# A change to a kernel

A Trainium2 kernel in Tile for eight cores. Each change is traced through the code before it is run; then its result is given, and at the end why.

## The inputs

From the reference program:

~~~python
D_MODEL = 2048
BATCH = 1
SEQ = 256
DEPTH = 2
N_EVEN = (DEPTH + 1) // 2
N_ODD = DEPTH // 2
A_KEY = 128
A_VAL = 128
A_HEADS = D_MODEL // A_VAL
A_KDIM = A_HEADS * A_KEY
A_WIDTH = A_HEADS * A_VAL
A_CHUNK = 64
A_F_MIN = 1e-6
B_HEAD_DIM = 64
B_WIDTH = D_MODEL
B_HEADS = B_WIDTH // B_HEAD_DIM
B_GROUPS = 4
B_STATE = 128
B_CONV = 4
B_CHUNK = 128
B_CONV_CH = B_WIDTH + 2 * B_GROUPS * B_STATE
EVEN_IN_SIZES = (A_KDIM, A_KDIM, A_WIDTH, A_WIDTH, B_WIDTH, B_CONV_CH, B_HEADS)
EVEN_IN = sum(EVEN_IN_SIZES)
EVEN_MIX = A_WIDTH + B_WIDTH
C_WIDTH = D_MODEL
C_KERNEL = 31
FFN_HIDDEN = -(-8 * D_MODEL // (3 * 256)) * 256
RMS_EPS = 1e-6
LN_EPS = 1e-5
kernel_name = 'hgrn2_mamba2_conformer_hybrid'
~~~

The reference program's inputs, by name, type and shape, before any split over the cores:

~~~text
x: bfloat16 [1, 256, 2048]
mix_pre_g: bfloat16 [2, 2048]
mix_post_g: bfloat16 [2, 2048]
ffn_pre_g: bfloat16 [2, 2048]
ffn_post_g: bfloat16 [2, 2048]
hgrn_lb_logits: bfloat16 [1, 2048]
even_w_in: bfloat16 [1, 2048, 13344]
hgrn_norm_g: bfloat16 [1, 2048]
ssd_conv_w: bfloat16 [1, 4, 3072]
ssd_conv_b: bfloat16 [1, 3072]
ssd_dt_bias: bfloat16 [1, 32]
ssd_a_log: bfloat16 [1, 32]
ssd_d: bfloat16 [1, 32]
ssd_norm_g: bfloat16 [1, 2048]
even_w_out: bfloat16 [1, 4096, 2048]
conf_w1: bfloat16 [1, 2048, 4096]
conf_b1: bfloat16 [1, 4096]
conf_dw_w: bfloat16 [1, 31, 2048]
conf_dw_b: bfloat16 [1, 2048]
conf_ln_g: bfloat16 [1, 2048]
conf_ln_b: bfloat16 [1, 2048]
conf_w2: bfloat16 [1, 2048, 2048]
conf_b2: bfloat16 [1, 2048]
ffn_w_gate: bfloat16 [2, 2048, 5632]
ffn_w_up: bfloat16 [2, 2048, 5632]
ffn_w_down: bfloat16 [2, 5632, 2048]
~~~

## The kernel

This version passes the check below. Parts that the changes do not touch are left out, as marked.

~~~python
import numpy as np
import ml_dtypes
import concourse.bass as bass
from concourse import mybir
BF = mybir.dt.bfloat16
F32 = mybir.dt.float32
I32 = mybir.dt.int32
I16 = mybir.dt.int16
ALU = mybir.AluOpType
ACT = mybir.ActivationFunctionType
GROUPS = [list(range(8))]
ALL8 = ("core_a", "core_b", "hbm")
LEVELS = (4, 8, 16, 32, 64, 128)
def input_shard_spec():
    return {
# ... lines 16 to 25 left out
        "ssd_dt_bias": (None, ALL8),
        "ssd_a_log": (None, ALL8),
        "ssd_d": (None, ALL8),
    }
def const_table():
    cols = {}
    parts = []
    at = 0
    def put(name, arr):
        nonlocal at
        cols[name] = (at, arr.shape[1])
        parts.append(arr.astype(np.float32).astype(ml_dtypes.bfloat16))
        at += arr.shape[1]
    i = np.arange(128)
    s, t = i[:, None], i[None, :]
    put("ident", (s == t))
    put("tri", (s <= t))
    put("sel", (s % 16 == i[None, :16]))
    put("m4", (s // 4 == t // 4) & (s <= t))
    for b in LEVELS[1:]:
        put("m%d" % b, (s // b == t // b) & (s % b < b // 2) & (t % b >= b // 2))
    return np.ascontiguousarray(np.concatenate(parts, axis=1)), cols
def kernel(tc, ins, outs):
    nc = tc.nc
    out = outs[0]
    ins = {n: v[tuple([slice(None)] * len(v.shape))] for n, v in ins.items()}
    pid = nc.partition_id()
    ctab, ccol = const_table()
    cdram = nc.inline_tensor(ctab, name="ctab")
    pair = np.zeros((8, 8), np.float32)
    for c in range(8):
        pair[c, (c // 2) * 2:(c // 2) * 2 + 2] = 1.0 / 512
    pdram = nc.inline_tensor(pair, name="pairtab")
    from contextlib import ExitStack
    es = ExitStack()
    with es:
        cp = es.enter_context(tc.sbuf_pool(name="const", bufs=1))
        wp = es.enter_context(tc.sbuf_pool(name="weights", bufs=13))
        ap_ = es.enter_context(tc.sbuf_pool(name="acts", bufs=1))
        st = es.enter_context(tc.sbuf_pool(name="small", bufs=2))
        pm = es.enter_context(tc.psum_pool(name="pmm", bufs=5))
        ps = es.enter_context(tc.psum_pool(name="psm", bufs=3))
        V, S, G, T, SY = nc.vector, nc.scalar, nc.gpsimd, nc.tensor, nc.sync
        def mmt(name="mm"):
            return pm.tile([128, 512], F32, name=name, tag="mm")
        def smt(name="sm"):
# ... lines 72 to 98 stand in the diff
            if dtype == F32:
                w = w.bitcast(F32)
            o, at = [], 0
            for n in sizes:
                o.append(w[:, at:at + n])
                at += n
            return o
        xt = wtile()[:].rearrange("p (a d) -> p a d", a=2)
        xv = ins["x"][0].rearrange("(a p) d -> p a d", p=128)
        for a in range(2):
            SY.dma_start(out=xt[:, a, :], in_=xv[:, a, :])
        cst = cp.tile([128, ctab.shape[1]], BF, name="cst")
        S.dma_start(out=cst[:], in_=cdram[:, :])
# ... lines 112 to 119 stand in the diff
            v = w[:].rearrange("p (k c) -> p k c", k=16)
            for k in range(0, 16, 8):
                SY.dma_start(out=v[:, k:k + 8, :width], in_=w_in[:, k:k + 8, bass.ds(base + pid * (step or width), width)])
            return v
        wf = load_in(2048, 256)
# ... lines 125 to 137 stand in the diff
        r_at = 0
        def prow(name, ap, n):
            nonlocal r_at
# ... lines 141 to 152 stand in the diff
        prow("b1g", ins["conf_b1"][0:1, bass.ds(2048 + pid * 256, 256)].rearrange("a (c p) -> (a c) p", p=128), 2)
        prow("lng", ins["conf_ln_g"].rearrange("a (c p) -> (a c) p", p=128), 2)
        prow("lnb", ins["conf_ln_b"].rearrange("a (c p) -> (a c) p", p=128), 2)
# ... lines 156 to 167 stand in the diff
        G.dma_start(out=psel[:], in_=pdram[bass.ds(pid, 1), :].broadcast_to([128, 8]))
        xo = wtile()[0:32, 0:2048]
        for a in range(2):
            G.dma_start(out=xo[16 * a:16 * a + 16, :], in_=ins["x"][0, bass.ds(pid * 16 + 128 * a, 16), :])
        wv = load_in(4096, 256)
        wz = load_in(8192, 256)
        wgt = load_in(6144, 256)
        wo_d = ins["even_w_out"][0]
        wo = []
        for j in range(2):
            w = wtile()[:].rearrange("p (k c) -> p k c", k=2)
            SY.dma_start(out=w, in_=wo_d[bass.ds(2048 * j + pid * 256, 256), :].rearrange("(k p) c -> p k c", p=128))
            wo.append(w)
        def load_ffn(l):
            g = ins["ffn_w_gate"][l].rearrange("(k p) c -> p k c", p=128)
            u = ins["ffn_w_up"][l].rearrange("(k p) c -> p k c", p=128)
            gu = []
            for j in range(2):
                pr = []
                for src in (g, u):
                    w = wtile()[:].rearrange("p (k c) -> p k c", k=16)
                    SY.dma_start(out=w, in_=src[:, :, j * 256:(j + 1) * 256])
                    pr.append(w)
                for c in range(2):
                    gu.append((pr[0][:, :, c * 128:(c + 1) * 128], pr[1][:, :, c * 128:(c + 1) * 128]))
            w = wtile()[:].rearrange("p (k c) -> p k c", k=16)
            SY.dma_start(out=w[:, :, 0:128], in_=g[:, :, 512:640])
            SY.dma_start(out=w[:, :, 128:256], in_=u[:, :, 512:640])
            gu.append((w[:, :, 0:128], w[:, :, 128:256]))
            w = wtile()[:].rearrange("p (k c) -> p k c", k=16)
            SY.dma_start(out=w[:, :, 0:64], in_=g[:, :, 640:704])
            SY.dma_start(out=w[:, :, 64:128], in_=u[:, :, 640:704])
            gu.append((w[:, :, 0:128], None))
            dn = []
            d = ins["ffn_w_down"][l]
            for j in range(2):
                w = wtile()[:].rearrange("p (k c) -> p k c", k=2)
                SY.dma_start(out=w, in_=d[j * 256:(j + 1) * 256, :].rearrange("(k p) c -> p k c", p=128))
                dn += [w[:, 0, :], w[:, 1, :]]
            w = wtile()[:].rearrange("p (k c) -> p k c", k=2)
            SY.dma_start(out=w[:, 0, :], in_=d[512:640, :])
            SY.dma_start(out=w[0:64, 1, :], in_=d[640:704, :])
            dn += [w[:, 0, :], w[0:64, 1, :]]
            return gu, dn
        idb = C("ident")
        selb = C("sel")
        trif = cp.tile([128, 128], F32, name="trif")
        V.tensor_copy(trif[:], C("tri"))
        onesM = cp.tile([128, 128], BF, name="onesM")
        V.memset(onesM[:], 1.0 / 2048)
        ones1 = cp.tile([128, 128], F32, name="ones1")
        V.memset(ones1[:], 1.0)
        onesb = cp.tile([1, 128], BF, name="onesb")
        V.memset(onesb[:], 1.0)
        u0T = wtile()[:].rearrange("p (k t) -> p k t", k=16)
        ss0 = st.tile([128, 2], F32, name="ss0")
# ... lines 224 to 250 stand in the diff
            T.transpose(tp[:, c, 0:5], stC[:, c * 128:(c + 1) * 128], idb[0:5, 0:5])
        V.tensor_copy(pC[:], tp[:, :, 0:5])
        def gvec(which, l):
# ... lines 254 to 278 stand in the diff
                T.matmul(pdt[:, a * 4:a * 4 + 4], lhsT=u0T[:, k, a * 128:(a + 1) * 128], rhs=wdt[:, k, :], start=(k == 0), stop=(k == 15))
        pq = mmt("pq")
# ... lines 281 to 297 stand in the diff
        dabs = st.tile([128, 8], F32, name="dabs")
# ... lines 299 to 310 stand in the diff
        T.matmul(pcs[:, 4:8], lhsT=trif[:], rhs=da[:, 1, :], start=False, stop=True)
        csT = cp.tile([128, 2, 4], F32, name="csT")
        V.tensor_copy(csT[:].rearrange("p a h -> p (a h)"), pcs[:, 0:8])
        L, Gm, XQ, XK = scratch(BF, [1536, 1536, 512, 512])
        L = L.rearrange("p (h c) -> p h c", h=4)
        Gm = Gm.rearrange("p (h c) -> p h c", h=4)
        for hd in range(4):
            pd = smt("pd")
            l0 = da[:, 0, hd:hd + 1].broadcast_to([128, 128])
            l1 = da[:, 1, hd:hd + 1].broadcast_to([128, 128])
            T.matmul(pd[:, 0:128], lhsT=l0, rhs=trif[:], start=True, stop=True)
            T.matmul(pd[:, 128:256], lhsT=l0, rhs=ones1[:, 0:128], start=True, stop=False)
            T.matmul(pd[:, 128:256], lhsT=l1, rhs=trif[:], start=False, stop=True)
            Dm = st.tile([128, 384], F32, name="Dm")
# ... lines 325 to 401 stand in the diff
            if b == 4:
# ... lines 403 to 408 stand in the diff
        T.matmul(pcb[:, 256:384], lhsT=BT[:, 128:256], rhs=CT[:, 128:256], start=True, stop=True)
        CB = ap_.tile([128, 384], BF, name="CB")
        V.tensor_tensor(CB[:, 0:128], pcb[:, 0:128], C("tri"), ALU.mult)
        V.tensor_copy(CB[:, 128:256], pcb[:, 128:256])
        V.tensor_tensor(CB[:, 256:384], pcb[:, 256:384], C("tri"), ALU.mult)
        V.tensor_tensor(Gm[:], L[:], CB[:].unsqueeze(1).broadcast_to([128, 4, 384]), ALU.mult)
        yz, osb, xx = scratch(F32, [512, 512, 1024])
        yz = yz.rearrange("p (a c) -> p a c", a=2)
        osb = osb.rearrange("p (a c) -> p a c", a=2)
        xx = xx.bitcast(BF)
        mixT = xx[:, 0:1024].rearrange("p (c t) -> p c t", c=4)
        xtok = xx[:, 1024:1536].rearrange("p (a c) -> p a c", a=2)
        xdt = xx[:, 1536:2048].rearrange("p (a c) -> p a c", a=2)
        for a in range(2):
            tpx = ps.tile([128, 2, 128], BF, name="tpx", tag="sm")
            for c in range(2):
                T.transpose(tpx[:, c, :], xbc[:, c, a * 128:(a + 1) * 128], idb[:])
# ... lines 426 to 431 stand in the diff
            for hd in range(4):
                o_ = py[:, hd * 64:(hd + 1) * 64]
                if a == 0:
                    T.matmul(o_, lhsT=Gm[:, hd, 0:128], rhs=xdt[:, 0, hd * 64:(hd + 1) * 64], start=True, stop=True)
                else:
                    T.matmul(o_, lhsT=Gm[:, hd, 128:256], rhs=xdt[:, 0, hd * 64:(hd + 1) * 64], start=True, stop=False)
                    T.matmul(o_, lhsT=Gm[:, hd, 256:384], rhs=xdt[:, 1, hd * 64:(hd + 1) * 64], start=False, stop=True)
            yd = st.tile([128, 256], F32, name="yd")
            V.tensor_tensor(yd[:].rearrange("p (h c) -> p h c", h=4), xtok[:, a, :].rearrange("p (h c) -> p h c", h=4),
                            dsk[:].unsqueeze(2).broadcast_to([128, 4, 64]), ALU.mult)
            V.tensor_tensor(yd[:], yd[:], py[:, 0:256], ALU.add)
            V.tensor_tensor(yz[:, a, :], yd[:], zs[:, a, :], ALU.mult)
            jk = st.tile([128, 256], F32, name="jk")
            S.activation(jk[:], yz[:, a, :], ACT.Square, accum_out=yss[:, a:a + 1])
        yall = cp.tile([128, 8, 2], F32, name="yall")
        def gather(dst, src, pattern="R p f -> S p R f"):
            with tc.collective(replica_groups=GROUPS, shared_outs=[dst], sems=1) as cc:
                (recv,) = cc.sems
                inc = cc.remote_dma_broadcast_einops(dst, src, remote_sem=recv, repeat=pattern)
                cc.wait_inc(recv, inc, acquire=[dst])
        gather(yall[:], yss[:])
        yms = st.tile([128, 2], F32, name="yms")
        ysel = st.tile([128, 8, 2], F32, name="ysel")
        V.tensor_tensor(ysel[:], yall[:], psel[:].unsqueeze(2).broadcast_to([128, 8, 2]), ALU.mult)
        V.tensor_reduce(yms[:], ysel[:].rearrange("p r a -> p a r"), mybir.AxisListType.X, ALU.add)
        yr = st.tile([128, 2], F32, name="yr")
        rsqrt(yr[:], yms[:], 2, 1e-6)
        def out_rows(lhs_of, rhs_list, nk, half, evac=("v", "s")):
            snd = ap_.tile([128, 2048], BF, name="snd", tag="snd", bufs=2)
            for n in range(4):
                po = mmt("po")
                for k in range(nk):
                    T.matmul(po[:], lhsT=lhs_of(k), rhs=rhs_list[k][:, n * 512:(n + 1) * 512], start=(k == 0), stop=(k == nk - 1))
                if n % 2:
                    V.tensor_copy(snd[:, n * 512:(n + 1) * 512], po[:])
                else:
                    S.copy(snd[:, n * 512:(n + 1) * 512], po[:])
            return snd
        def exchange(snd, half, l, which_post, which_pre, l_pre, bias=None, final=False):
            rx = ap_.tile([128, 2048], BF, name="rx", tag="rx", bufs=2)
            with tc.collective(replica_groups=GROUPS, shared_outs=[rx[:]], sems=1) as cc:
                (recv,) = cc.sems
                inc = cc.remote_dma_broadcast_einops(rx[:], snd[:], remote_sem=recv, rearrange="R (S p) f -> S (R p) f")
                cc.wait_inc(recv, inc, acquire=[rx[:]])
            mt = ps.tile([128, 16, 16], F32, name="mt", tag="sm")
            for k in range(16):
                T.matmul(mt[:, k, :], lhsT=rx[:, k * 128:(k + 1) * 128], rhs=selb[:], start=True, stop=True)
            m = mt[:]
            if bias is not None:
                mb = st.tile([128, 16, 16], F32, name="mb")
                V.tensor_tensor(mb[:], mt[:], bias.unsqueeze(2).broadcast_to([128, 16, 16]), ALU.add)
                m = mb[:]
            def meansq(src):
                sq = st.tile([128, 16, 16], BF, name="sq")
                S.activation(sq[:], src, ACT.Square)
                ssp = ps.tile([128, 16], F32, name="ssp", tag="sm")
                for k in range(16):
                    T.matmul(ssp[:], lhsT=onesM[:], rhs=sq[:, k, :], start=(k == 0), stop=(k == 15))
                return ssp
            def bc(r):
                return r[:].unsqueeze(1).broadcast_to([128, 16, 16])
            ssp = meansq(m)
            t1 = st.tile([128, 16, 16], F32, name="t1")
            V.tensor_tensor(t1[:], m, gvec(which_post, l).unsqueeze(2).broadcast_to([128, 16, 16]), ALU.mult)
            r = st.tile([128, 16], F32, name="rr")
            rsqrt(r[:], ssp[:], 16, 1e-6)
            V.tensor_tensor(t1[:], t1[:], bc(r), ALU.mult)
            hh = h[:, half, :, :]
            V.tensor_tensor(hh, hh, t1[:], ALU.add)
            u = st.tile([128, 16, 16], BF, name="u")
            if final:
                V.tensor_copy(u[:], hh)
            else:
                ssp = meansq(hh)
                hg = st.tile([128, 16, 16], F32, name="hg")
                V.tensor_tensor(hg[:], hh, gvec(which_pre, l_pre).unsqueeze(2).broadcast_to([128, 16, 16]), ALU.mult)
                r2 = st.tile([128, 16], F32, name="rr2")
                rsqrt(r2[:], ssp[:], 16, 1e-6)
                V.tensor_tensor(u[:], hg[:], bc(r2), ALU.mult)
# ... lines 511 to 516 stand in the diff
        for a in range(2):
            po = smt("poh")
            for hd in range(2):
                o_ = po[:, hd * 128:(hd + 1) * 128]
                if a == 0:
                    T.matmul(o_, lhsT=Sd[:, hd, 0, :], rhs=vtok[:, 0, hd * 128:(hd + 1) * 128], start=True, stop=True)
                else:
                    T.matmul(o_, lhsT=S01[:, hd, :], rhs=vtok[:, 0, hd * 128:(hd + 1) * 128], start=True, stop=False)
                    T.matmul(o_, lhsT=Sd[:, hd, 1, :], rhs=vtok[:, 1, hd * 128:(hd + 1) * 128], start=False, stop=True)
            for hd in range(2):
# ... lines 527 to 534 stand in the diff
                V.scalar_tensor_tensor(on[:, hd * 128:(hd + 1) * 128], osb[:, a, hd * 128:(hd + 1) * 128], onr[:, a * 2 + hd:a * 2 + hd + 1],
                                       gs[:, a, hd * 128:(hd + 1) * 128], ALU.mult, ALU.mult)
            V.tensor_scalar(on[:, 256:512], yz[:, a, :], yr[:, a:a + 1], None, ALU.mult)
            tpo = ps.tile([128, 4, 128], BF, name="tpo", tag="sm")
            for c in range(4):
                T.transpose(tpo[:, c, :], on[:, c * 128:(c + 1) * 128], idb[:])
            for c in range(4):
# ... lines 542 to 547 stand in the diff
                wg, wu = gu[j]
                pg_ = mmt("pgu")
                for i, w in enumerate((wg, wu)):
                    if w is None:
                        continue
# ... lines 553 to 567 stand in the diff
            w = wtile()[:].rearrange("p (k c) -> p k c", k=16)
            SY.dma_start(out=w, in_=w1d[:, :, bass.ds(2048 * j + pid * 256, 256)])
            w1.append(w)
# ... lines 571 to 578 stand in the diff
        lall = cp.tile([128, 2, 8, 2], F32, name="lall")
        for a in range(2):
            ut = uts[a]
            for c in range(2):
                pw = mmt("pw1")
                for j in range(2):
# ... lines 585 to 592 stand in the diff
                o_ = pcv[:, c * 128:(c + 1) * 128]
                T.matmul(o_, lhsT=onesb[:], rhs=dwb[:, c * 128:(c + 1) * 128], start=True, stop=False)
                for k in range(31):
                    T.matmul(o_, lhsT=cpad[:, c, a * 128 + k:a * 128 + k + 128], rhs=ddiag[:, k * 2 + c, :], start=False, stop=(k == 30))
            y = st.tile([128, 256], F32, name="yc")
            S.activation(y[:], pcv[:, 0:256], ACT.Identity, accum_out=lst[:, a, 0:1])
            jk = st.tile([128, 256], F32, name="jk")
            S.activation(jk[:], pcv[:, 0:256], ACT.Square, accum_out=lst[:, a, 1:2])
            gather(lall[:, a, :, :], lst[:, a, :])
            ls = st.tile([128, 2], F32, name="ls")
            V.tensor_reduce(ls[:], lall[:, a, :, :].rearrange("p r s -> p s r"), mybir.AxisListType.X, ALU.add)
            V.tensor_scalar(ls[:], ls[:], 1.0 / 2048, None, ALU.mult)
            var = st.tile([128, 1], F32, name="var")
            V.tensor_tensor(var[:], ls[:, 0:1], ls[:, 0:1], ALU.mult)
            V.tensor_tensor(var[:], ls[:, 1:2], var[:], ALU.subtract)
            V.tensor_scalar(var[:], var[:], 0.0, None, ALU.max)
            lr = st.tile([128, 1], F32, name="lr")
            rsqrt(lr[:], var[:], 1, 1e-5)
            yn = st.tile([128, 256], BF, name="yn")
            V.tensor_scalar(yn[:], y[:], ls[:, 0:1], lr[:], ALU.subtract, ALU.mult)
            tpc = ps.tile([128, 2, 128], BF, name="tpc", tag="sm")
# ... lines 614 to 620 stand in the diff
            snd = ffn(a, uts[a], gu1, dn1)
            hf = exchange(snd, a, 1, 3, None, None, final=True)
            fin = ap_.tile([128, 2048], BF, name="fin", tag="snd", bufs=2)
            hc = wtile()[:, 0:2048].rearrange("p (k r t) -> p k r t", k=16, r=8)
            V.tensor_copy(hc[:, 0:8].rearrange("p k r t -> p r k t"), hf[:, :, 0:8, :])
            G.tensor_copy(hc[:, 8:16].rearrange("p k r t -> p r k t"), hf[:, :, 8:16, :])
            hcf = hc[:].rearrange("p k r t -> p k (r t)")
            for q in range(2):
                tpf = pm.tile([128, 8, 128], BF, name="tpf", tag="mm")
                for k in range(8):
                    T.transpose(tpf[:, k, :], hcf[:, q * 8 + k, :], idb[:])
                if q:
                    V.tensor_copy(fin[:, q * 1024:(q + 1) * 1024], tpf[:].rearrange("p k t -> p (k t)"))
                else:
                    S.copy(fin[:, q * 1024:(q + 1) * 1024], tpf[:].rearrange("p k t -> p (k t)"))
            SY.dma_start(out=out[0, a * 128:(a + 1) * 128, :], in_=fin[:])
~~~

## The check

Each version is built for the chip and then run in the instruction-level simulator with its race detector on. The run must end, and the outputs must be finite and agree with the reference within bounds. A version can fail by a data race, a semaphore race, a deadlock, NaN or inf, wrong values, a read of memory that it has not written, or a refusal by the build. The simulator fills memory that was never written with NaN and refuses most reads of bytes that still belong to an earlier tile. Tile gives a tile its slot at its first write; tiles of one tag take their slots in the order in which the code first writes them, while other ready work may be reordered; a deadlock over slots is found when the kernel is built. The race detector takes semaphore waits and drains, with what follows from them, as order. Queue order serves between TensorE's matmuls and transposes, except in the row-tile case below; on another engine it does not order a compute instruction's write after an earlier compute instruction's read, whatever the distance. It also counts as data races, when nothing orders them, two engines on one PSUM bank and 32-partition quadrant, reads included; two matmuls from different row tiles of one tiling mode into one bank and quadrant; and two Pool instructions in which different Q7 cores both read or both write the same 16 partitions, the cores being counted from each operand's start partition. A wait on an engine's compute instruction covers its earlier compute instructions. Most reads of SBUF or PSUM bytes last written under another tensor's name are refused, padding included.

## Change 1, to the kernel above

~~~diff
--- before.py
+++ after.py
@@ -72,27 +72,15 @@
             return ps.tile([128, 512], F32, name=name, tag="sm")
         def wtile():
             return wp.tile([128, 4096], BF, name="w", tag="w")
-        def rsqrt(dst, ms, n, eps):
+        def rsqrt(dst, ms, n, eps, scale=1.0):
             x = st.tile([128, n], F32, name="rx_x", tag="rs_x%d" % n)
-            V.tensor_scalar(x[:], ms, eps, None, ALU.add)
-            yi = st.tile([128, n], I32, name="rx_i", tag="rs_i%d" % n)
-            V.tensor_scalar(yi[:], x[:].bitcast(I32), 1, None, ALU.logical_shift_right)
-            yj = st.tile([128, n], I32, name="rx_j", tag="rs_j%d" % n)
-            V.tensor_scalar(yj[:], yi[:], -1.0, 1597463007.0, ALU.mult, ALU.add)
-            y = yj[:].bitcast(F32)
-            xh = st.tile([128, n], F32, name="rx_h", tag="rs_h%d" % n)
-            V.tensor_scalar(xh[:], x[:], -0.5, None, ALU.mult)
-            for it in range(3):
-                a = st.tile([128, n], F32, name="rx_a", tag="rs_a%d" % n)
-                V.tensor_tensor(a[:], y, y, ALU.mult)
-                b = st.tile([128, n], F32, name="rx_b", tag="rs_b%d" % n)
-                V.tensor_tensor(b[:], a[:], xh[:], ALU.mult)
-                if it == 2:
-                    V.scalar_tensor_tensor(dst, b[:], 1.5, y, ALU.add, ALU.mult)
-                else:
-                    y2 = st.tile([128, n], F32, name="rx_y", tag="rs_y%d" % n)
-                    V.scalar_tensor_tensor(y2[:], b[:], 1.5, y, ALU.add, ALU.mult)
-                    y = y2[:]
+            S.activation(x[:], ms, ACT.Ln, bias=eps_ap[eps], scale=scale)
+            S.activation(dst, x[:], ACT.Exp, scale=-0.5)
+        eps_ap = {}
+        for e_ in (1e-6, 1e-5):
+            t_ = cp.tile([128, 1], F32, name="eps")
+            V.memset(t_[:], e_)
+            eps_ap[e_] = t_[:]
         S.preload_act_table_set("natural_log_exp_and_others")
         def scratch(dtype, sizes):
             w = wtile()[:]
@@ -112,8 +100,9 @@
         def C(name):
             a, n = ccol[name]
             return cst[:, a:a + n]
-        gpre0 = ap_.tile([128, 2048], BF, name="gpre0", tag="snd", bufs=2)
-        S.dma_start(out=gpre0[:], in_=ins["mix_pre_g"][0:1, :].broadcast_to([128, 2048]))
+        stA = cp.tile([128, 128], BF, name="stA")
+        for i, nm in enumerate(("mix_pre_g", "mix_post_g", "ffn_pre_g", "ffn_post_g")):
+            S.dma_start(out=stA[32 * i:32 * i + 32, :], in_=ins[nm].rearrange("l (k p) -> (l k) p", p=128))
         w_in = ins["even_w_in"][0].rearrange("(k p) c -> p k c", p=128)
         def load_in(base, width, step=None):
             w = wtile()
@@ -125,13 +114,22 @@
         wdt = cp.tile([128, 16, 4], BF, name="wdt")
         SY.dma_start(out=wdt[:], in_=w_in[:, :, bass.ds(13312 + pid * 4, 4)])
         wq = load_in(0, 256)
-        wxs = load_in(10240, 256)
         wbc = wtile()[:].rearrange("p (k c) -> p k c", k=16)
         for j in range(2):
             SY.dma_start(out=wbc[:, :, j * 128:(j + 1) * 128], in_=w_in[:, :, bass.ds(12288 + 512 * j + (pid // 2) * 128, 128)])
-        stA = cp.tile([128, 128], BF, name="stA")
-        for i, nm in enumerate(("mix_pre_g", "mix_post_g", "ffn_pre_g", "ffn_post_g")):
-            G.dma_start(out=stA[32 * i:32 * i + 32, :], in_=ins[nm].rearrange("l (k p) -> (l k) p", p=128))
+        wxs = load_in(10240, 256)
+        dtb = cp.tile([128, 4], BF, name="dtb")
+        G.dma_start(out=dtb[:], in_=ins["ssd_dt_bias"].broadcast_to([128, 4]))
+        alog = cp.tile([128, 4], BF, name="alog")
+        G.dma_start(out=alog[:], in_=ins["ssd_a_log"].broadcast_to([128, 4]))
+        dsk = cp.tile([128, 4], BF, name="dsk")
+        G.dma_start(out=dsk[:], in_=ins["ssd_d"].broadcast_to([128, 4]))
+        stC = cp.tile([5, 512], BF, name="stC")
+        for r_, n_, nm in ((0, 4, "ssd_conv_w"), (4, 1, "ssd_conv_b")):
+            src = ins[nm][0] if n_ == 4 else ins[nm]
+            G.dma_start(out=stC[r_:r_ + n_, 0:256], in_=src[:, bass.ds(pid * 256, 256)])
+            G.dma_start(out=stC[r_:r_ + n_, 256:384], in_=src[:, bass.ds(2048 + (pid // 2) * 128, 128)])
+            G.dma_start(out=stC[r_:r_ + n_, 384:512], in_=src[:, bass.ds(2560 + (pid // 2) * 128, 128)])
         stB = cp.tile([128, 128], BF, name="stB")
         V.memset(stB[:], 0.0)
         rows = {}
@@ -141,12 +139,6 @@
             rows[name] = r_at
             G.dma_start(out=stB[r_at:r_at + n, :], in_=ap)
             r_at += n
-        stC = cp.tile([5, 512], BF, name="stC")
-        for r_, n_, nm in ((0, 4, "ssd_conv_w"), (4, 1, "ssd_conv_b")):
-            src = ins[nm][0] if n_ == 4 else ins[nm]
-            G.dma_start(out=stC[r_:r_ + n_, 0:256], in_=src[:, bass.ds(pid * 256, 256)])
-            G.dma_start(out=stC[r_:r_ + n_, 256:384], in_=src[:, bass.ds(2048 + (pid // 2) * 128, 128)])
-            G.dma_start(out=stC[r_:r_ + n_, 384:512], in_=src[:, bass.ds(2560 + (pid // 2) * 128, 128)])
         prow("ag", ins["hgrn_norm_g"].rearrange("a (c p) -> (a c) p", p=128), 2)
         prow("bg", ins["ssd_norm_g"].rearrange("a (c p) -> (a c) p", p=128), 2)
         prow("b1a", ins["conf_b1"][0:1, bass.ds(pid * 256, 256)].rearrange("a (c p) -> (a c) p", p=128), 2)
@@ -156,12 +148,6 @@
         prow("b2", ins["conf_b2"].rearrange("a (c p) -> (a c) p", p=128), 16)
         prow("dw", ins["conf_dw_w"][0].rearrange("k (c p) -> (k c) p", p=128), 62)
         assert r_at <= 128, r_at
-        dtb = cp.tile([128, 4], BF, name="dtb")
-        G.dma_start(out=dtb[:], in_=ins["ssd_dt_bias"].broadcast_to([128, 4]))
-        alog = cp.tile([128, 4], BF, name="alog")
-        G.dma_start(out=alog[:], in_=ins["ssd_a_log"].broadcast_to([128, 4]))
-        dsk = cp.tile([128, 4], BF, name="dsk")
-        G.dma_start(out=dsk[:], in_=ins["ssd_d"].broadcast_to([128, 4]))
         dwb = cp.tile([1, 256], BF, name="dwb")
         G.dma_start(out=dwb[:], in_=ins["conf_dw_b"])
         psel = cp.tile([128, 8], F32, name="psel")
@@ -224,27 +210,32 @@
         junk = ap_.tile([128, 2048], BF, name="junk", tag="rx", bufs=2)
         S.activation(junk[:], xt[:, 0, :], ACT.Square, accum_out=ss0[:, 0:1])
         junk2 = ap_.tile([128, 2048], BF, name="junk2", tag="rx", bufs=2)
-        V.scalar_tensor_tensor(junk2[:], xt[:, 1, :], 1.0 / 2048, xt[:, 1, :], ALU.mult, ALU.mult, accum_out=ss0[:, 1:2])
-        V.tensor_scalar(ss0[:, 0:1], ss0[:, 0:1], 1.0 / 2048, None, ALU.mult)
-        r0 = st.tile([128, 2], F32, name="r0")
-        rsqrt(r0[:], ss0[:], 2, 1e-6)
-        for a in range(2):
-            xs_ = ap_.tile([128, 2048], BF, name="xscaled", tag="ut", bufs=2)
-            V.scalar_tensor_tensor(xs_[:], xt[:, a, :], r0[:, a:a + 1], gpre0[:], ALU.mult, ALU.mult)
-            for q in range(2):
-                tp = pm.tile([128, 8, 128], BF, name="tp", tag="mm")
-                for k in range(8):
-                    T.transpose(tp[:, k, :], xs_[:, (q * 8 + k) * 128:(q * 8 + k + 1) * 128], idb[:])
-                if q == 0:
-                    V.tensor_copy(u0T[:, q * 8:q * 8 + 8, a * 128:(a + 1) * 128], tp[:])
-                else:
-                    S.copy(u0T[:, q * 8:q * 8 + 8, a * 128:(a + 1) * 128], tp[:])
+        V.scalar_tensor_tensor(junk2[:], xt[:, 1, :], 1.0, xt[:, 1, :], ALU.mult, ALU.mult, accum_out=ss0[:, 1:2])
         pA = cp.tile([128, 128], F32, name="pA")
         pB = cp.tile([128, 128], F32, name="pB")
-        for src, dst in ((stA, pA), (stB, pB)):
+        def param_transpose(src, dst):
             tp = ps.tile([128, 128], BF, name="tpp", tag="sm")
             T.transpose(tp[:], src[:], idb[:])
             V.tensor_copy(dst[:], tp[:])
+        param_transpose(stA, pA)
+        r0 = st.tile([128, 2], F32, name="r0")
+        xsc = []
+        for a in range(2):
+            rsqrt(r0[:, a:a + 1], ss0[:, a:a + 1], 1, 1e-6, scale=1.0 / 2048)
+            xs_ = ap_.tile([128, 2048], BF, name="xscaled", tag="ut", bufs=2)
+            V.tensor_scalar(xs_[:], xt[:, a, :], r0[:, a:a + 1], None, ALU.mult)
+            xsc.append(xs_)
+        for q in range(4):
+            tp = pm.tile([128, 4, 256], BF, name="tp", tag="mm")
+            for a in range(2):
+                for k in range(4):
+                    T.transpose(tp[:, k, a * 128:(a + 1) * 128], xsc[a][:, (q * 4 + k) * 128:(q * 4 + k + 1) * 128], idb[:])
+            for k in range(4):
+                kt = q * 4 + k
+                if k % 2 == 0:
+                    V.tensor_scalar(u0T[:, kt, :], tp[:, k, :], pA[:, kt:kt + 1], None, ALU.mult)
+                else:
+                    S.activation(u0T[:, kt, :], tp[:, k, :], ACT.Copy, scale=pA[:, kt:kt + 1])
         pC = cp.tile([128, 4, 5], F32, name="pC")
         tp = ps.tile([128, 4, 6], BF, name="tpp", tag="sm")
         for c in range(4):
@@ -254,25 +245,20 @@
             return pA[:, which * 32 + l * 16:which * 32 + l * 16 + 16]
         def pcol(name, c=0):
             return pB[:, rows[name] + c:rows[name] + c + 1]
-        h = cp.tile([128, 2, 16, 16], F32, name="h")
-        tp = ps.tile([128, 16, 32], BF, name="tph", tag="sm")
-        for k in range(16):
-            T.transpose(tp[:, k, :], xo[:, k * 128:(k + 1) * 128], idb[0:32, 0:32])
-        for a in range(2):
-            V.tensor_copy(h[:, a, :, :], tp[:, :, a * 16:(a + 1) * 16])
         cdiag = cp.tile([128, 16, 128], BF, name="cdiag")
         for k in range(4):
             for c in range(4):
                 V.tensor_scalar(cdiag[:, c * 4 + k, :], idb[:], pC[:, c, k:k + 1], None, ALU.mult)
-        ddiag = cp.tile([128, 62, 128], BF, name="ddiag")
-        for i in range(62):
-            G.tensor_scalar(ddiag[:, i, :], idb[:], pB[:, rows["dw"] + i:rows["dw"] + i + 1], None, ALU.mult)
         def proj_cm(dst, w, c):
             for k in range(16):
                 T.matmul(dst, lhsT=w[:, k, c * 128:(c + 1) * 128], rhs=u0T[:, k, :], start=(k == 0), stop=(k == 15))
+        act_order = tc.manual_schedule(engines={mybir.EngineType.Activation})
+        act_order.__enter__()
         pf = mmt("pf")
-        for c in range(2):
-            proj_cm(pf[:, c * 256:(c + 1) * 256], wf, c)
+        pf2 = mmt("pf2")
+        for k in range(16):
+            for c, p_ in ((0, pf), (1, pf2)):
+                T.matmul(p_[:, 0:256], lhsT=wf[:, k, c * 128:(c + 1) * 128], rhs=u0T[:, k, :], start=(k == 0), stop=(k == 15))
         pdt = smt("pdt")
         for a in range(2):
             for k in range(16):
@@ -281,17 +267,15 @@
         for c in range(2):
             proj_cm(pq[:, c * 256:(c + 1) * 256], wq, c)
         fc, ef, nl, B = scratch(F32, [512] * 4)
-        V.tensor_scalar(fc[:], pf[:], -30.0, None, ALU.max)
-        S.activation(ef[:], fc[:], ACT.Exp, scale=-1.0)
-        S.activation(nl[:], ef[:], ACT.Ln, bias=1.0)
+        for c, p_ in ((0, pf), (1, pf2)):
+            V.tensor_scalar(fc[:, c * 256:(c + 1) * 256], p_[:, 0:256], -30.0, None, ALU.max)
+        S.activation(ef, fc, ACT.Exp, scale=-1.0)
+        S.activation(nl, ef, ACT.Ln, bias=1.0)
         FLOOR = 13.815510557964274
-        V.tensor_scalar(nl[:], nl[:], FLOOR, None, ALU.min)
-        V.tensor_tensor_scan(B[:], ones1[:, 0:1].broadcast_to([128, 512]), nl[:], 0.0, ALU.mult, ALU.add)
-        r1 = fc
-        V.tensor_scalar(r1[:], ef[:], 1.0, None, ALU.add)
-        V.reciprocal(r1[:], r1[:])
         kk = ap_.tile([128, 512], BF, name="kk")
-        V.tensor_tensor(kk[:], ef[:], r1[:], ALU.mult)
+        V.tensor_tensor(fc, fc, nl, ALU.add)
+        V.tensor_scalar(nl, nl, FLOOR, None, ALU.min)
+        V.tensor_tensor_scan(B, ones1[:, 0:1].broadcast_to([128, 512]), nl, 0.0, ALU.mult, ALU.add)
         dx = st.tile([128, 8], F32, name="dx")
         V.tensor_tensor(dx[:].rearrange("p (a h) -> p a h", a=2), pdt[:, 0:8].rearrange("p (a h) -> p a h", a=2),
                         dtb[:].unsqueeze(1).broadcast_to([128, 2, 4]), ALU.add)
@@ -299,12 +283,31 @@
         V.scalar_tensor_tensor(dabs[:], dx[:], -1.0, dx[:], ALU.mult, ALU.min)
         S.activation(dabs[:], dabs[:], ACT.Exp)
         S.activation(dabs[:], dabs[:], ACT.Ln, bias=1.0)
+        aexp = st.tile([128, 4], F32, name="aexp")
+        S.activation(aexp[:], alog[:], ACT.Exp)
+        S.activation(kk[:], fc, ACT.Exp, scale=-1.0)
         dt = cp.tile([128, 2, 4], F32, name="dt")
         V.scalar_tensor_tensor(dt[:].rearrange("p a h -> p (a h)"), dx[:], 0.0, dabs[:], ALU.max, ALU.add)
-        aexp = st.tile([128, 4], F32, name="aexp")
-        S.activation(aexp[:], alog[:], ACT.Exp)
         da = cp.tile([128, 2, 4], F32, name="da")
         V.tensor_tensor(da[:], dt[:], aexp[:].unsqueeze(1).broadcast_to([128, 2, 4]), ALU.mult)
+        E = {}
+        Es = scratch(BF, [512] * 8)
+        Dl = ap_.tile([128, 512], F32, name="Dl", tag="Dl", bufs=2)
+        Bv = B.rearrange("p (b m) -> p b m", m=4)
+        V.tensor_tensor(Dl[:].rearrange("p (b m) -> p b m", m=4), Bv, Bv[:, :, 1:2].broadcast_to([128, 128, 4]), ALU.subtract)
+        for nm, sc in (("q4", -1.0), ("k4", 1.0)):
+            E[nm] = Es.pop()
+            S.activation(E[nm], Dl[:], ACT.Exp, scale=sc)
+        for n_, b in enumerate(LEVELS[1:] + (256,)):
+            m = b // 2
+            Dl = ap_.tile([128, 512], F32, name="Dl", tag="Dl", bufs=2)
+            Bv = B.rearrange("p (b h m) -> p b h m", h=2, m=m)
+            Dv = Dl[:].rearrange("p (b h m) -> p b h m", h=2, m=m)
+            ref = Bv[:, :, 0, m - 1:m].broadcast_to([128, 512 // b, m])
+            G.tensor_tensor(Dv[:, :, 0, :], Bv[:, :, 0, :], ref, ALU.subtract)
+            V.tensor_tensor(Dv[:, :, 1, :], ref, Bv[:, :, 1, :], ALU.subtract)
+            E[b] = Es.pop()
+            S.activation(E[b], Dl[:], ACT.Exp)
         pcs = smt("pcs")
         T.matmul(pcs[:, 0:4], lhsT=trif[:], rhs=da[:, 0, :], start=True, stop=True)
         T.matmul(pcs[:, 4:8], lhsT=ones1[:, 0:128], rhs=da[:, 0, :], start=True, stop=False)
@@ -325,77 +328,31 @@
             V.tensor_scalar(Dm[:, 0:256], pd[:, 0:256], csT[:, 0, hd:hd + 1], 0.0, ALU.subtract, ALU.max)
             V.tensor_scalar(Dm[:, 256:384], pd[:, 128:256], csT[:, 1, hd:hd + 1], 0.0, ALU.subtract, ALU.max)
             S.activation(L[:, hd, :], Dm[:], ACT.Exp, scale=-1.0)
-        E = {}
-        Es = scratch(BF, [512] * 8)
-        Dl = ap_.tile([128, 512], F32, name="Dl", tag="Dl", bufs=2)
-        Bv = B[:].rearrange("p (b m) -> p b m", m=4)
-        V.tensor_tensor(Dl[:].rearrange("p (b m) -> p b m", m=4), Bv, Bv[:, :, 1:2].broadcast_to([128, 128, 4]), ALU.subtract)
-        for nm, sc in (("q4", -1.0), ("k4", 1.0)):
-            E[nm] = Es.pop()
-            S.activation(E[nm][:], Dl[:], ACT.Exp, scale=sc)
-        for b in LEVELS[1:] + (256,):
-            m = b // 2
-            Dl = ap_.tile([128, 512], F32, name="Dl", tag="Dl", bufs=2)
-            Bv = B[:].rearrange("p (b h m) -> p b h m", h=2, m=m)
-            Dv = Dl[:].rearrange("p (b h m) -> p b h m", h=2, m=m)
-            ref = Bv[:, :, 0, m - 1:m].broadcast_to([128, 512 // b, m])
-            V.tensor_tensor(Dv[:, :, 0, :], Bv[:, :, 0, :], ref, ALU.subtract)
-            V.tensor_tensor(Dv[:, :, 1, :], ref, Bv[:, :, 1, :], ALU.subtract)
-            E[b] = Es.pop()
-            S.activation(E[b][:], Dl[:], ACT.Exp)
         S.preload_act_table_set("silu_and_others")
         qs = ap_.tile([128, 512], BF, name="qs")
         S.activation(qs[:], pq[:], ACT.Silu)
-        xpad = ap_.tile([128, 4, 259], BF, name="xpad")
-        V.memset(xpad[:, :, 0:3], 0.0)
-        for w, base in ((wxs, 0), (wbc, 2)):
-            px = mmt("px")
-            for c in range(2):
-                proj_cm(px[:, c * 256:(c + 1) * 256], w, c)
-            V.tensor_copy(xpad[:, base:base + 2, 3:259], px[:].rearrange("p (c t) -> p c t", c=2))
-        xbc = ap_.tile([128, 4, 256], BF, name="xbc")
-        for c in range(4):
-            pc = smt("pc")
-            for k in range(4):
-                T.matmul(pc[:, 0:256], lhsT=cdiag[:, c * 4 + k, :], rhs=xpad[:, c, k:k + 256], start=(k == 0), stop=(k == 3))
-            S.activation(xbc[:, c, :], pc[:, 0:256], ACT.Silu, bias=pC[:, c, 4:5])
-        vtok = ap_.tile([128, 2, 256], BF, name="vtok")
-        zs = ap_.tile([128, 2, 256], BF, name="zs")
-        gs = ap_.tile([128, 2, 256], BF, name="gs")
-        for a in range(2):
-            pv = mmt("pv")
-            for i, w in enumerate((wv, wz)):
-                for k in range(16):
-                    T.matmul(pv[:, i * 256:(i + 1) * 256], lhsT=u0T[:, k, a * 128:(a + 1) * 128], rhs=w[:, k, :], start=(k == 0), stop=(k == 15))
-            V.tensor_copy(vtok[:, a, :], pv[:, 0:256])
-            S.activation(zs[:, a, :], pv[:, 256:512], ACT.Silu)
-        pg = mmt("pg")
-        for a in range(2):
-            for k in range(16):
-                T.matmul(pg[:, a * 256:(a + 1) * 256], lhsT=u0T[:, k, a * 128:(a + 1) * 128], rhs=wgt[:, k, :], start=(k == 0), stop=(k == 15))
-        S.activation(gs[:].rearrange("p a c -> p (a c)"), pg[:], ACT.Silu)
         Sd = ap_.tile([128, 2, 2, 128], BF, name="Sd")
         S01 = ap_.tile([128, 2, 128], BF, name="S01")
-        for b in LEVELS + (256,):
+        def score_level(b):
             if b == 4:
-                V.tensor_tensor(XQ[:], qs[:], E["q4"][:], ALU.mult)
-                V.tensor_tensor(XK[:], kk[:], E["k4"][:], ALU.mult)
-                XKb, XQb = XK, XQ
+                V.tensor_tensor(XQ, qs[:], E["q4"], ALU.mult)
+                V.tensor_tensor(XK, kk[:], E["k4"], ALU.mult)
+                xk, xq = XK, XQ
             else:
                 m = b // 2
                 X = ap_.tile([128, 512], BF, name="X", tag="X", bufs=2)
-                vw = lambda t_: t_[:].rearrange("p (b h m) -> p b h m", h=2, m=m)
-                V.tensor_tensor(vw(X)[:, :, 0, :], vw(kk)[:, :, 0, :], vw(E[b])[:, :, 0, :], ALU.mult)
-                V.tensor_tensor(vw(X)[:, :, 1, :], vw(qs)[:, :, 1, :], vw(E[b])[:, :, 1, :], ALU.mult)
-                XKb = XQb = X[:]
+                vw = lambda t_: t_.rearrange("p (b h m) -> p b h m", h=2, m=m)
+                V.tensor_tensor(vw(X[:])[:, :, 0, :], vw(kk[:])[:, :, 0, :], vw(E[b])[:, :, 0, :], ALU.mult)
+                V.tensor_tensor(vw(X[:])[:, :, 1, :], vw(qs[:])[:, :, 1, :], vw(E[b])[:, :, 1, :], ALU.mult)
+                xk = xq = X[:]
             psS = smt("psS")
             if b == 256:
                 for hd in range(2):
-                    T.matmul(psS[:, hd * 128:(hd + 1) * 128], lhsT=XKb[:, hd * 256:hd * 256 + 128], rhs=XQb[:, hd * 256 + 128:hd * 256 + 256], start=True, stop=True)
+                    T.matmul(psS[:, hd * 128:(hd + 1) * 128], lhsT=xk[:, hd * 256:hd * 256 + 128], rhs=xq[:, hd * 256 + 128:hd * 256 + 256], start=True, stop=True)
                 V.tensor_copy(S01[:].rearrange("p h t -> p (h t)"), psS[:, 0:256])
-                continue
+                return
             for j in range(4):
-                T.matmul(psS[:, j * 128:(j + 1) * 128], lhsT=XKb[:, j * 128:(j + 1) * 128], rhs=XQb[:, j * 128:(j + 1) * 128], start=True, stop=True)
+                T.matmul(psS[:, j * 128:(j + 1) * 128], lhsT=xk[:, j * 128:(j + 1) * 128], rhs=xq[:, j * 128:(j + 1) * 128], start=True, stop=True)
             msk = C("m%d" % b).unsqueeze(1).broadcast_to([128, 4, 128])
             Sdv = Sd[:].rearrange("p h a t -> p (h a) t")
             pv3 = psS[:].rearrange("p (j t) -> p j t", j=4)
@@ -403,6 +360,34 @@
                 V.tensor_tensor(Sdv, pv3, msk, ALU.mult)
             else:
                 V.copy_predicated(Sdv, msk.bitcast(I16), pv3)
+        xpad = ap_.tile([128, 4, 259], BF, name="xpad")
+        V.memset(xpad[:, :, 0:3], 0.0)
+        xbc = ap_.tile([128, 4, 256], BF, name="xbc")
+        def conv_pair(w, base):
+            px = mmt("px")
+            for c in range(2):
+                proj_cm(px[:, c * 256:(c + 1) * 256], w, c)
+            V.tensor_copy(xpad[:, base:base + 2, 3:259], px[:].rearrange("p (c t) -> p c t", c=2))
+            for c in range(base, base + 2):
+                pc = smt("pc")
+                for k in range(4):
+                    T.matmul(pc[:, 0:256], lhsT=cdiag[:, c * 4 + k, :], rhs=xpad[:, c, k:k + 256], start=(k == 0), stop=(k == 3))
+                S.activation(xbc[:, c, :], pc[:, 0:256], ACT.Silu, bias=pC[:, c, 4:5])
+        score_level(4)
+        score_level(8)
+        conv_pair(wbc, 2)
+        for b in LEVELS[2:] + (256,):
+            score_level(b)
+        conv_pair(wxs, 0)
+        vtok = ap_.tile([128, 2, 256], BF, name="vtok")
+        zs = ap_.tile([128, 2, 256], BF, name="zs")
+        gs = ap_.tile([128, 2, 256], BF, name="gs")
+        def proj_tm(w):
+            p_ = mmt("ptm")
+            for a in range(2):
+                for k in range(16):
+                    T.matmul(p_[:, a * 256:(a + 1) * 256], lhsT=u0T[:, k, a * 128:(a + 1) * 128], rhs=w[:, k, :], start=(k == 0), stop=(k == 15))
+            return p_
         BT, CT = xbc[:, 2, :], xbc[:, 3, :]
         pcb = smt("pcb")
         T.matmul(pcb[:, 0:256], lhsT=BT[:, 0:128], rhs=CT, start=True, stop=True)
@@ -426,6 +411,13 @@
             V.tensor_copy(xtok[:, a, :], tpx[:].rearrange("p c t -> p (c t)"))
             V.tensor_tensor(xdt[:, a, :].rearrange("p (h c) -> p h c", h=4), xtok[:, a, :].rearrange("p (h c) -> p h c", h=4),
                             dt[:, a, :].unsqueeze(2).broadcast_to([128, 4, 64]), ALU.mult)
+        pv = proj_tm(wv)
+        V.tensor_copy(vtok[:].rearrange("p a c -> p (a c)"), pv[:])
+        pz = proj_tm(wz)
+        S.activation(zs[:].rearrange("p a c -> p (a c)"), pz[:], ACT.Silu)
+        pg = proj_tm(wgt)
+        S.activation(gs[:].rearrange("p a c -> p (a c)"), pg[:], ACT.Silu)
+        act_order.__exit__(None, None, None)
         yss = cp.tile([128, 2], F32, name="yss")
         for a in range(2):
             py = smt("py")
@@ -511,6 +503,17 @@
             ut = ap_.tile([128, 8, 256], BF, name="ut", tag="ut", bufs=2)
             gather(ut[:], u[:].rearrange("p k t -> p (k t)"))
             return ut[:].rearrange("p r (k t) -> p r k t", k=16)
+        h = cp.tile([128, 2, 16, 16], F32, name="h")
+        tp = ps.tile([128, 16, 32], BF, name="tph", tag="sm")
+        for k in range(16):
+            T.transpose(tp[:, k, :], xo[:, k * 128:(k + 1) * 128], idb[0:32, 0:32])
+        for a in range(2):
+            V.tensor_copy(h[:, a, :, :], tp[:, :, a * 16:(a + 1) * 16])
+        param_transpose(stB, pB)
+        ddiag = cp.tile([128, 62, 128], BF, name="ddiag")
+        def build_ddiag(lo, hi):
+            for i in range(lo, hi):
+                V.tensor_scalar(ddiag[:, i, :], idb[:], pB[:, rows["dw"] + i:rows["dw"] + i + 1], None, ALU.mult)
         uts = [None, None]
         oss = cp.tile([128, 4], F32, name="oss")
         onr = st.tile([128, 4], F32, name="onr")
@@ -527,8 +530,7 @@
                 jk = st.tile([128, 128], F32, name="jk2")
                 S.activation(jk[:], po[:, hd * 128:(hd + 1) * 128], ACT.Square, accum_out=oss[:, a * 2 + hd:a * 2 + hd + 1])
             V.tensor_copy(osb[:, a, :], po[:, 0:256])
-        V.tensor_scalar(oss[:], oss[:], 1.0 / 128, None, ALU.mult)
-        rsqrt(onr[:], oss[:], 4, 1e-6)
+        rsqrt(onr[:], oss[:], 4, 1e-6, scale=1.0 / 128)
         for a in range(2):
             on = st.tile([128, 512], BF, name="on")
             for hd in range(2):
@@ -542,6 +544,10 @@
                 V.tensor_scalar(mixT[:, c, a * 128:(a + 1) * 128], tpo[:, c, :], pcol("ag" if c < 2 else "bg", c % 2), None, ALU.mult)
             snd = out_rows(lambda k: mixT[:, k, a * 128:(a + 1) * 128], [wo[0][:, 0, :], wo[0][:, 1, :], wo[1][:, 0, :], wo[1][:, 1, :]], 4, a)
             uts[a] = exchange(snd, a, 0, 1, 2, 0)
+        def sigmoid(t, x):
+            S.activation(t, x, ACT.Exp, scale=-1.0)
+            S.activation(t, t, ACT.Ln, bias=1.0)
+            S.activation(t, t, ACT.Exp, scale=-1.0)
         def ffn(half, ut, gu, dn):
             hT = ap_.tile([128, 6, 128], BF, name="hT", tag="hT", bufs=2)
             for j in range(6):
@@ -553,15 +559,19 @@
                     for k in range(16):
                         T.matmul(pg_[:, i * 128:(i + 1) * 128], lhsT=w[:, k, :], rhs=ut[:, :, k, :], start=(k == 0), stop=(k == 15))
                 n = 128 if j < 5 else 64
-                sg = st.tile([128, 128], BF, name="sg")
-                S.activation(sg[0:n, :], pg_[0:n, 0:128], ACT.Silu)
                 up = pg_[:, 128:256] if j < 5 else pg_[64:128, 0:128]
-                V.tensor_tensor(hT[0:n, j, :], sg[0:n, :], up, ALU.mult)
+                gc = st.tile([128, 128], F32, name="gc")
+                V.tensor_scalar(gc[0:n, :], pg_[0:n, 0:128], -40.0, None, ALU.max)
+                sg = st.tile([128, 128], F32, name="sg")
+                sigmoid(sg[0:n, :], gc[0:n, :])
+                V.tensor_tensor(gc[0:n, :], gc[0:n, :], up, ALU.mult)
+                V.tensor_tensor(hT[0:n, j, :], gc[0:n, :], sg[0:n, :], ALU.mult)
             return out_rows(lambda k: hT[:, k, :] if k < 5 else hT[0:64, 5, :], dn, 6, half)
         gu, dn = load_ffn(0)
         for a in range(2):
             snd = ffn(a, uts[a], gu, dn)
             uts[a] = exchange(snd, a, 0, 3, 0, 1)
+            build_ddiag(31 * a, 31 * a + 31)
         w1d = ins["conf_w1"][0].rearrange("(k p) c -> p k c", p=128)
         w1 = []
         for j in range(2):
@@ -571,8 +581,6 @@
         w2 = wtile()[:].rearrange("p (k c) -> p k c", k=2)
         SY.dma_start(out=w2, in_=ins["conf_w2"][0].rearrange("(k p) c -> p k c", p=128))
         gu1, dn1 = load_ffn(1)
-        b1gh = cp.tile([128, 2], F32, name="b1gh")
-        V.tensor_scalar(b1gh[:], pB[:, rows["b1g"]:rows["b1g"] + 2], 0.5, None, ALU.mult)
         cpad = ap_.tile([128, 2, 286], BF, name="cpad")
         V.memset(cpad[:, :, 0:30], 0.0)
         lst = cp.tile([128, 2, 2], F32, name="lst")
@@ -585,8 +593,8 @@
                     for k in range(16):
                         T.matmul(pw[:, j * 128:(j + 1) * 128], lhsT=w1[j][:, k, c * 128:(c + 1) * 128], rhs=ut[:, :, k, :], start=(k == 0), stop=(k == 15))
                 th = st.tile([128, 128], F32, name="th")
-                S.activation(th[:], pw[:, 128:256], ACT.Tanh, bias=b1gh[:, c:c + 1], scale=0.5)
-                V.tensor_scalar(th[:], th[:], 0.5, 0.5, ALU.mult, ALU.add)
+                V.tensor_scalar(th[:], pw[:, 128:256], pcol("b1g", c), -40.0, ALU.add, ALU.max)
+                sigmoid(th[:], th[:])
                 V.scalar_tensor_tensor(cpad[:, c, 30 + a * 128:30 + (a + 1) * 128], pw[:, 0:128], pcol("b1a", c), th[:], ALU.add, ALU.mult)
             pcv = smt("pcv")
             for c in range(2):
@@ -614,7 +622,12 @@
             cT = st.tile([128, 2, 128], BF, name="cT")
             for c in range(2):
                 T.transpose(tpc[:, c, :], yn[:, c * 128:(c + 1) * 128], idb[:])
-                S.activation(cT[:, c, :], tpc[:, c, :], ACT.Silu, bias=pcol("lnb", c), scale=pcol("lng", c))
+                lx = st.tile([128, 128], F32, name="lx")
+                V.tensor_scalar(lx[:], tpc[:, c, :], pcol("lng", c), pcol("lnb", c), ALU.mult, ALU.add)
+                lc = st.tile([128, 128], F32, name="lc")
+                V.tensor_scalar(lc[:], lx[:], -40.0, None, ALU.max)
+                sigmoid(lc[:], lc[:])
+                V.tensor_tensor(cT[:, c, :], lx[:], lc[:], ALU.mult)
             snd = out_rows(lambda k: cT[:, k, :], [w2[:, 0, :], w2[:, 1, :]], 2, a)
             uts[a] = exchange(snd, a, 1, 1, 2, 1, bias=pB[:, rows["b2"]:rows["b2"] + 16])
         for a in range(2):
~~~

### Trace

1. The hunks in the diff's order.
- rsqrt becomes Ln then Exp on ScalarE, with new tiles `eps` in `cp` (bufs=1), stored in `eps_ap`.
- `gpre0` goes; `stA` loads move to the S queue.
- wbc/wxs load order is swapped; `dtb`, `alog`, `dsk`, `stC` load earlier on G.
- The input norm uses `xsc`, PSUM `tp` [128,4,256] BF, tag "mm", and gains from `pA`.
- `h`, the `stB` transpose and `ddiag` move later.
- `manual_schedule` on Activation is opened; `pf` splits into `pf`, `pf2`.
- `kk` becomes an Exp of a sum; the E block moves before `pcs`, with a G half.
- `score_level`, `conv_pair` and `proj_tm` reorder the mixer.
- Norm scales fold into rsqrt; silu and tanh become `sigmoid` with tiles `gc`, `sg`, `lx`, `lc`.

2. rsqrt arithmetic. `S.activation(x[:], ms, ACT.Ln, bias=eps_ap[eps], scale=scale)` gives ln(scale*ms+eps), and `S.activation(dst, x[:], ACT.Exp, scale=-0.5)` gives (scale*ms+eps)^-0.5. The Trainium skill's ScalarE activation page says ACTIVATE computes func(scale*in + bias), with the bias an immediate or a [128,1] pointer. `ms` may be `ssp` in PSUM, which ScalarE reads. The call sites: `ss0` is now an unscaled sum with scale 1/2048, `oss` uses 1/128, `yms` and `ssp` are already means, and `var` is a variance. Values agree.

3. Storage of the bias tiles. The lines are `for e_ in (1e-6, 1e-5):`, `t_ = cp.tile([128, 1], F32, name="eps")`, `V.memset(t_[:], e_)`, `eps_ap[e_] = t_[:]`. `cp` is opened with `name="const", bufs=1`. No tag is given, so the tag is the default, which is the same for both trips, whether it comes from the variable `t_` or the name "eps". Trip 1 makes tile P (1e-6); trip 2 makes tile Q (1e-5). Both belong to one tag with one slot. Is Q able to get a slot while P is still needed?

4. Following P and Q. P's memset takes the only slot. Q's memset is Q's first write and needs that slot, so it has to come after P's release, and P's release depends on every accessor of P. P's accessors are every rsqrt with 1e-6: the first at `rsqrt(r0[:, a:a + 1], ss0[:, a:a + 1], 1, 1e-6, scale=1.0 / 2048)`, then `yr`, `onr`, and `r`, `r2` in each `exchange`. The last is in the final call, `hf = exchange(snd, a, 1, 3, None, None, final=True)`, trip a=1, at `rsqrt(r[:], ssp[:], 16, 1e-6)`.
Q's reader is `rsqrt(lr[:], var[:], 1, 1e-5)` in the convolution loop, a=0 and a=1.

5. Does any reader of P depend on a reader of Q? For a=0, `lr` feeds `yn`, which feeds `tpc`, `lx`, `cT`, then `snd = out_rows(...)`, then `uts[a] = exchange(snd, a, 1, 1, 2, 1, bias=...)`. Inside that exchange `ssp` comes from `meansq(m)`, and `rsqrt(r[:], ssp[:], 16, 1e-6)` reads P. So the chain is: P's release waits for this rsqrt, this rsqrt waits for `lr`, `lr` waits for Q's memset, and Q's memset waits for P's release. The cycle closes whatever the scheduler picks, since each link is a data or slot dependence and not a choice of order. The old rsqrt held eps as an immediate, `V.tensor_scalar(x[:], ms, eps, None, ALU.add)`, so nothing long-lived shared a tag there. This is a slot deadlock, and it is found when the kernel is built.

6. Could the two tiles avoid sharing? Only if each call had its own tag or `bufs=2`; neither is on the line. Elsewhere the code writes `tag=` and `bufs=2` explicitly where two live tiles share, as for `Dl` and `X`. The finding stands.

7. The weight slots under the new order, thirteen of tag "w". In order: xt, wf, wq, wbc, wxs, xo, wv, wz, wgt, wo twice, u0T, then `fc, ef, nl, B` is the thirteenth. `Es` is the fourteenth and takes a slot freed by `xt` after `xsc`; the L scratch follows once `wf` is read, and `yz` once `wq` is read. `load_ffn(0)` takes nine more after `xo` has been read for `h`. Every needed release lies earlier in program order, so no cycle arises here.

8. PSUM. `tp` is 4*256*2 = 2048 bytes, one bank. Five "mm" slots: `pf`, `pf2` and `pq` are live together, with `pq` held until `S.activation(qs[:], pq[:], ACT.Silu)`, then `px` and `ptm` cycle. Three "sm" slots: `pdt` is freed by `dx`, `pcs` by `csT`, each `psS` and `pc` by its evacuation. The Activation order held by `act_order` is the code's own order, which is consistent with every producer shown: `E`, `L`, `qs`, `xbc`, `zs`, `gs`.

9. The mixer values. `kk` is exp(-(fc+nl)) with nl = ln(1+e^-fc), that is e^-fc/(1+e^-fc), as before, and `V.tensor_tensor(fc, fc, nl, ALU.add)` precedes the FLOOR clamp of nl. In the E loop G writes half 0 and V half 1 of `Dl`, which are disjoint columns in SBUF, so GpSimd touches no PSUM. For b=8 the reference has shape [128,64,4], as Dv's halves do.

10. The sigmoid. The input is clamped at -40, so exp reaches about 2.4e17 and Ln of one plus that is near 40; the result is finite. For j=5, `up = pg_[64:128, 0:128]` is the same cross-partition read as in the old product, and only one input is in PSUM. `pB` is written by `param_transpose(stB, pB)` before `build_ddiag` and `pcol`; `pA` is written before its use in u0T.

11. Weighing. Steps 7 to 10 leave nothing that comes first or that is certain. The cycle of steps 4 and 5 is independent of schedule and appears at build, before any run. The forecast is a deadlock over the single `eps` slot of `cp`, between the 1e-5 memset and the 1e-6 readers downstream of `lr`.

Verdict before the run: it deadlocks (chance of passing: 5 in 100).

### Result

The version deadlocked.

~~~text
concourse.bass_interp.DeadlockException: Deadlock detected!
Tile eps_121 (needed by I-122, InstMemset from kernel.py::82) is waiting for a slot of tag 'eps' (without tag= or offset=, a tile's tag is its name) of pool 'const' (bufs=1); all of that tag's slots are held by eps_119.
If the tiles on a line above must be live at the same time, raise bufs= for their tag or give some of them another tag.
Core 0, ins I-2064, InstActivation from kernel.py::77 deadlocked waiting for instruction I-122, InstMemset from kernel.py::82 to complete in instruction I-2064
Core 0, ins I-2065, InstActivation from kernel.py::78 deadlocked waiting for instruction I-2064, InstActivation from kernel.py::77 to complete in instruction I-2065
Core 0, ins I-2067, InstTensorScalarPtr from kernel.py::620 deadlocked waiting for instruction I-2065, InstActivation from kernel.py::78 to complete in instruction I-2067
Core 0, ins I-2070, InstMatmult from kernel.py::624 deadlocked waiting for instruction I-2067, InstTensorScalarPtr from kernel.py::620 to complete in instruction I-2070
Core 0, ins I-2072, InstTensorScalarPtr from kernel.py::626 deadlocked waiting for instruction I-2070, InstMatmult from kernel.py::624 to complete in instruction I-2072
Core 0, ins I-2074, InstTensorScalarPtr from kernel.py::628 deadlocked waiting for instruction I-2072, InstTensorScalarPtr from kernel.py::626 to complete in instruction I-2074
Core 0, ins I-2075, InstActivation from kernel.py::548 deadlocked waiting for instruction I-2074, InstTensorScalarPtr from kernel.py::628 to complete in instruction I-2075
Core 0, ins I-2076, InstActivation from kernel.py::549 deadlocked waiting for instruction I-2075, InstActivation from kernel.py::548 to complete in instruction I-2076
Core 0, ins I-2077, InstActivation from kernel.py::550 deadlocked waiting for instruction I-2076, InstActivation from kernel.py::549 to complete in instruction I-2077
Core 0, ins I-2078, InstTensorTensor from kernels/tile_o
~~~

## Trying a fix

Steps 3 to 5 found it: tile eps_121, written by memset I-122 at line 82, waits for the one slot of tag 'eps' in 'const', held by eps_119, while I-2064, the 1e-5 Ln, waits for I-122. Both tiles need slots together. The message is cut.

~~~diff
--- before.py
+++ after.py
@@ -79,5 +79,5 @@
         eps_ap = {}
         for e_ in (1e-6, 1e-5):
-            t_ = cp.tile([128, 1], F32, name="eps")
+            t_ = cp.tile([128, 1], F32, name="eps", tag="eps", bufs=2)
             V.memset(t_[:], e_)
             eps_ap[e_] = t_[:]
~~~

Exactly two tiles are made under the tag, so two slots let both memsets run without any release, and the cycle loses its slot link. The extra column costs very little SBUF. The risk is a hidden second fault: the thirteen weight slots, the three and five PSUM slots under the fixed Activation order, or values after the new exponentials. The counts of steps 7 and 8 argue against the slot faults. Chance of passing: 83 in 100.

The patched version passed the check.

The run confirms that the second slot ends the deadlock and that no other fault the check can see remains on these inputs; the patched version was not run on a chip. The patch cures the fault for the check. It adds no order and takes back no line of the change; its price is one more small slot in `const`. The printed code shows no other place with the same slip.

## Why change 1 failed

Tiles that share a tag share its `bufs` slots, and when all of that tag's slots are held, a later tile's first write waits until every access of a tile holding one of them is done. Two such tiles can take turns only if no access of the first depends on the second tile's first write, directly or through a reader of the second; here one does, as step 5 shows. Before the change, `rsqrt` took eps as an immediate, so there was no tile to hold a slot.

On a chip. The build stops while the instructions are being ordered, so no program exists and nothing reaches a chip.

The trace in hindsight. The forecast was right, and by the real cause. Steps 3 to 5 decided it.

One detail in step 4 is false: "`r`, `r2` in each `exchange`". With `final=True` the branch runs `V.tensor_copy(u[:], hh)` instead, so those calls use `r` alone. The cycle is unaffected.

Recounted and holding: thirteen "w" tiles up to the `fc` scratch, nine in `load_ffn(0)`, 2048 bytes for `tp`, [128,64,4] for b=8, about 2.4e17 for exp(40).

The result settles the tag doubt left open in step 3: the name sets it. The patched version, which differs from the failing one only in the tag and `bufs=2` of that tile, supports the closures in steps 7 to 10 as far as the check reaches. The trace named no second fault.

To carry over. When a change creates tiles in a loop and keeps them all for later use, check that each has its own tag or that `bufs` covers them; in a `bufs=1` pool a repeated name with no tag and no `bufs=` on the tile is a single slot. Where they share a slot, see whether any access of the first tile depends on a write or a reader of the second.
